# A change to a kernel

A Trainium2 kernel in raw Bass. Each change is traced through the code before it is run; then its result is given, and at the end why.

## The inputs

From the reference program:

~~~python
D_MODEL = 1024
BATCH = 1
SEQ = 256
DEPTH = 2
GRID_W = 64
CTX_LEN = 256
N_MIXERS = 2
N_HEADS = 16
N_KV_HEADS = 4
HEAD_DIM = D_MODEL // N_HEADS
GROUP = N_HEADS // N_KV_HEADS
Q_DIM = N_HEADS * HEAD_DIM
KV_DIM = N_KV_HEADS * HEAD_DIM
WINDOW = 128
BLOCK = 128
ROPE_THETA = 10000.0
ROPE_QUARTER = HEAD_DIM // 4
CONV_WIDTH = 3
D_FF = 2816
N_MOD = 9
RMS_EPS = 1e-6
NEG_INF = -1e30
HALF_STEP = 0.5
DEPTH_2 = 1
HEAD_DIM_2 = 64
ROPE_DIM = HEAD_DIM_2 // 4
ROPE_THETA_2 = 500000.0
NORM_EPS = 1e-6
ATTN_SCALE = HEAD_DIM_2 ** -0.5
NSA_HEADS = 8
NSA_GROUPS = 2
NSA_REP = NSA_HEADS // NSA_GROUPS
CMP_LEN = 32
CMP_STRIDE = 16
CMP_HIDDEN = 256
SEL_BLOCK = 64
SEL_TOPN = 8
WINDOW_2 = 512
WIN_QBLOCK = 128
NSA_QCHUNK = 64
MOBA_HEADS = 8
MOBA_BLOCK = 256
MOBA_TOPK = 3
MOBA_QCHUNK = 16
PAD_MULT = 256
D_FF_2 = ((-(-8 * D_MODEL // 3)) + 255) // 256 * 256
PLE_DIM = 256
IN_COLS = sum(IN_SPLITS)
IN_CUTS = tuple(int(c) for c in np.cumsum(IN_SPLITS)[:-1])
def setup_inputs(seed=0):
    out = dict(first_inputs(seed))
    for name, value in second_inputs(seed + 1).items():
        if name != "x":
            out[name + "_2"] = value
    return out
def setup_inputs(seed=0):
    import zlib
    import numpy as np
    out = dict(_drawn_inputs(seed))
    spreads = {}
    factors = {'attn_sink': 8.0,
     'nsa_q_gain_2': 7.18,
     'nsa_kc_gain_2': 8.0,
     'nsa_ks_gain_2': 8.0,
     'nsa_kw_gain_2': 8.0,
     'nsa_pe_k_2': 8.0,
     'nsa_pe_v_2': 3.951,
     'moba_q_gain_2': 7.178,
     'moba_k_gain_2': 8.0,
     'g_ple_2': 3.98}
    for name, (base, spread) in spreads.items():
        noise = np.random.default_rng([zlib.crc32(name.encode()), seed]).standard_normal(out[name].shape)
        drawn = base * np.exp(spread * noise) if base else spread * noise
        out[name] = __import__('jax').numpy.asarray(drawn.astype(out[name].dtype))
    for name, factor in factors.items():
        out[name] = (out[name] * factor).astype(out[name].dtype)
    return out
~~~

## The kernel

This version passes the check below. Parts that the changes do not touch are left out, as marked.

~~~python
from collections import namedtuple
from contextlib import ExitStack
import concourse.bass as bass
from concourse import mybir
F32 = mybir.dt.float32
F32R = mybir.dt.float32r
I32 = mybir.dt.int32
ALU = mybir.AluOpType
ACT = mybir.ActivationFunctionType
P = 128
D = 1024
NC = D // P
S = 256
# ... lines 14 to 16 left out
HID = max(FFN_HALVES)
assert sum(FFN_HALVES) * P == D_FF
N_MOD = 9
HD = 64
# ... lines 21 to 31 left out
X, Z = 0, 1
# ... lines 33 to 36 left out
def weight_units():
    units, first = [], {}
    def phase(name, ul, elems, src=None, at=0, cols=COLS[X]):
        first[name] = len(units)
# ... lines 41 to 81 left out
UNITS, FIRST = weight_units()
COUNT = {name: sum(u.phase == name for u in UNITS) for name in FIRST}
def phase_units(*names):
    return [u for name in names for u in range(FIRST[name], FIRST[name] + COUNT[name])]
# ... lines 86 to 108 left out
def build(nc, t, out, vec_at):
    pe, dve, act, sp, pool = nc.tensor, nc.vector, nc.scalar, nc.sync, nc.gpsimd
    mem = ExitStack()
    def sb(name, shape, dt=F32, stack=None):
        return (stack or mem).enter_context(nc.sbuf_tensor(name, list(shape), dt))
    def sem(name):
        return nc.alloc_semaphore(name)
# ... lines 116 to 119 left out
    ident, ones, head_ones, swap1 = (mats[:, j, :] for j in range(4))
# ... lines 121 to 126 left out
    sq = sb("sq", [P, 2, T2])
    ssum = sb("ssum", [P, 2, T2])
    tok = sb("tok", [P, 9])
    stats = sb("stats", [P, 5, 64])
# ... lines 131 to 137 stand in the diff
    ring = [gate_tmp[:, 0, :], gate_tmp[:, 1, :], prod[:, 0, :], prod[:, 1, :]]
    pair_slots = [gate_tmp, prod]
    b1 = ExitStack()
    h1 = [sb(f"h{j}", [P, NC, T2], F32R, b1) for j in range(2)]
# ... lines 142 to 150 stand in the diff
    kv_raw = sb("kv_raw", [P, 8 * S], F32, apart)
    sb("skip1", [P, NC, T2], F32, apart)
    q_raw = sb("q_raw", [P, NC, S], F32, apart)
    apart.close()
    hid1 = [sb(f"hid{j}", [P, HID, T2], F32R, b1) for j in range(2)]
# ... lines 156 to 182 left out
    dump = ps_s[:, 2:4, :].rearrange("p a n -> p (a n)")
# ... lines 184 to 212 left out
    def vec(name, j=0, n=1):
        a = vec_at[name] + j
        return vecs[:, a:a + n]
# ... lines 216 to 244 left out
    BESIDE = {
# ... lines 246 to 300 left out
    att1 = attention_plan(items1, hid1, 0, 0, [ps_g[:, 0:2, :]],
                          [gate_tmp[:], sq[:], q_flat[:, 0], q_flat[:, 1]],
                          [ps_s[:, 2:4, :], ps_g[:, 2:4, :]], [prod[:], ssum[:]])
    att2 = attention_plan(items2, hid2, len(items1) // 2, NC, [ps_g[:, 0:2, :]],
                          [t_[:, :, n:n + S] for n in (0, S) for t_ in (gate_tmp, sq)],
# ... lines 306 to 313 left out
    consts_in = sem("consts_in")
    x_in, ctx_in = sem("x_in"), sem("ctx_in")
    band_in, rope1_in = sem("band_in"), sem("rope1_in")
    p_there = sem("p_there")
# ... lines 318 to 334 stand in the diff
    ab_made = sem("ab_made")
    n_mult, n_shift, n_high, n_low, o_scaled, o_mult, o_added = (
        [sem(f"{n}_{s}") for s in "xz"]
        for n in ("n_mult", "n_shift", "n_high", "n_low", "o_scaled", "o_mult", "o_added"))
# ... lines 339 to 344 left out
        sem(n) for n in ("i_scores", "i_top", "i_max", "i_exp", "i_total", "i_sum", "i_normed", "i_turned", "i_copied",
                         "i_out", "i_half", "i_kept", "i_sink"))
    gn_hi, gn_lo = sem("gn_hi"), sem("gn_lo")
    roots_kept, gates_made, rooted, shift_kept, prod_made = (
        sem(n) for n in ("roots_kept", "gates_made", "rooted", "shift_kept", "prod_made"))
# ... lines 350 to 353 left out
        sem(n) for n in ("br_logits", "br_rooted", "br_sig", "br_turned", "br_copied", "br_made"))
    r_square, r_summed, r_var, r_std, r_rows, r_spread, r_normed = (
        sem(n) for n in ("r_square", "r_summed", "r_var", "r_std", "r_rows", "r_spread", "r_normed"))
    r_swapped, r_cos, r_sin, r_rotated = (sem(n) for n in ("r_swapped", "r_cos", "r_sin", "r_rotated"))
    c_first, c_hidden, c_turned, c_hid_c, c_second = (
        sem(n) for n in ("c_first", "c_hidden", "c_turned", "c_hid_c", "c_second"))
    kc_copied, vc_copied, kc_squared, kc_summed, kc_var, kc_std, kc_step, kc_swapped, kc_made = (
        sem(n) for n in ("kc_copied", "vc_copied", "kc_squared", "kc_summed", "kc_var", "kc_std", "kc_step",
                         "kc_swapped", "kc_made"))
    merge_a, merge_sum, merge_hi, merge_lo = (sem(n) for n in ("merge_a", "merge_sum", "merge_hi", "merge_lo"))
    p_hi, p_lo = sem("p_hi"), sem("p_lo")
    pair_mult, pair_added = sem("pair_mult"), sem("pair_added")
# ... lines 366 to 388 stand in the diff
            for g in MOD_OF.get(u - 3, ()):
                if g >= N_FIRST + 2:
                    sp.wait_ge(mod_step, 2 * (g - N_FIRST - 1))
                sp.dma_start(mod_raw[g % 2][:], t["w_mod"][g]).then_inc(mod_in[g % 2], 16)
        for pair in range(NC // 2):
            two = slice(2 * pair, 2 * pair + 2)
            sp.wait_ge(pair_added, pair + 1)
            sp.dma_start(out[:, two, :], x[:, two, 0:S]).then_inc(stored, 16)
        sp.wait_ge(stored, 16 * (NC // 2))
# ... lines 398 to 413 stand in the diff
        def sums(r, s):
            if r == 0:
                pe.wait_ge(consts_in, 48)
            pe.wait_ge(sq_added[s], added_ahead(r + 1, s))
            summed = [pair_of(ssum, s)[:, a, :] for a in range(2)]
# ... lines 419 to 421 left out
            for j in range(2):
                for n, part in enumerate(summed):
                    mm = pe.matmul(ps_s[:, s, S + j:S + j + 1], part[:, j * P:(j + 1) * P],
                                   ones[:, 0:1], start=(n == 0), stop=(n == len(summed) - 1))
            mm.then_inc(sums_done[s], 1)
        def spread_out(r, s):
            pe.wait_ge(rstd_made[s], r + 1)
            for j in range(2):
                mm = pe.matmul(ps_s[:, s, j * P:(j + 1) * P],
                               tok[:, 4 * s + 2 + j:4 * s + 3 + j].to_broadcast([P, P]), ident, start=True, stop=True)
            mm.then_inc(spread[s], 1)
# ... lines 433 to 437 left out
        def feature_unit(u, acts, kc, mt, ready=None, beside=None, one_bank=False):
            w = [w_[u % 2][:, 0:kc * mt * P].rearrange("p (k n) -> p k n", k=kc) for w_ in (w_hi, w_lo)]
            cs = SHIFTED if UNITS[u].phase[:3] == "gu3" else UNITS[u].cols
            for half in range(2):
# ... lines 442 to 444 left out
                for m in range(mt):
                    for k in range(half * kc // 2, (half + 1) * kc // 2):
# ... lines 447 to 450 left out
                        for n, (wp, ap) in enumerate(PARTS):
                            at = own_bank(u)[:, m, :] if one_bank else ps_g[:, 2 * (u % 2) + m, cs]
                            mm = pe.matmul(at, w[wp][:, k, m * P:(m + 1) * P], acts[ap][:, k, cs],
                                           start=(k == 0 and n == 0 and not (one_bank and m)),
                                           stop=(k == kc - 1 and n == 2 and (m == mt - 1 or not one_bank)))
                mm.then_inc(half_done if half == 0 else unit_done, 1)
        def token_unit(u, acts, beside=None):
# ... lines 458 to 460 left out
            for i in range(UNITS[u].cols.start // P, UNITS[u].cols.stop // P):
                for k in range(NC):
                    if beside is not None:
                        beside(i * NC + k)
                    for n, (wp, ap) in enumerate(PARTS):
                        mm = pe.matmul(ps_g[:, 2 * (u % 2) + i // 2, S * (i % 2):S * (i % 2) + S],
                                       acts[ap][:, k, i * P:(i + 1) * P], w[wp][:, k, :],
                                       start=(k == 0 and n == 0), stop=(k == NC - 1 and n == 2))
                    if k == NC // 2 - 1 and (i + 1) * P == UNITS[u].cols.stop:
                        mm.then_inc(half_done, 1)
            mm.then_inc(unit_done, 1)
        def feature_phase(name, acts, kc, mt, ready=None, beside=None):
            for n, u in enumerate(phase_units(name)):
                feature_unit(u, acts, kc, mt, ready if n == 0 else None,
                             None if beside is None else lambda at, n=n: beside(n, at))
        def root_at(i, sums_i, spread_i):
            def beside(n, at):
                if (n, at) == sums_i:
                    sums(sum_in(i), X)
                if (n, at) == spread_i:
                    spread_out(sum_in(i), X)
            return beside
        def norms_at(s, o, sums_o, spread_o, i, sums_i, spread_i):
            def beside(n, at):
                if (n, at) == sums_o:
                    sums(sum_out(o), s)
                if (n, at) == spread_o:
                    spread_out(sum_out(o), s)
                if (n, at) == sums_i:
                    sums(sum_in(i), s)
                if (n, at) == spread_i:
                    spread_out(sum_in(i), s)
# ... lines 493 to 518 left out
        def conv():
# ... lines 520 to 523 left out
            feature_phase("conv_outx", hid1, NC, 2, lambda k: pe.wait_ge(half_lo, b + k // 2 + 1))
# ... lines 525 to 531 left out
        def attention(a):
# ... lines 533 to 540 left out
            def turn_probs(t_):
# ... lines 542 to 544 left out
                for h in range(2):
                    it = a.items[2 * t_ + h]
                    pe.wait_ge(i_normed, 2 * (a.b + t_) + h + 1)
                    for k in range(-(-it.n // P)):
                        w = min(P, it.n - k * P)
                        mm = pe.transpose(a.turned[t_ % banks][0:w, h, k * P:(k + 1) * P],
                                          a.scores[t_ % len(a.scores)][:, h, k * P:k * P + w], ident)
                mm.then_inc(i_turned, 1)
            def outputs(t_):
# ... lines 554 to 559 left out
                for k in range(last):
                    for h in range(2):
                        it = a.items[2 * t_ + h]
                        mm = pe.matmul(ps_s[it.half * HD:(it.half + 1) * HD, a.closed[2 * t_] % 2,
# ... lines 564 to 566 left out
                mm.then_inc(i_out, 1)
# ... lines 568 to 599 left out
        def branch_matmuls():
            pe.wait_ge(gn_lo, 1)
            for k in range(NC):
                for n, (wp, ap) in enumerate(PARTS):
                    mm = pe.matmul(ps_s[0:24, 2, 0:S], gn[wp][:, k * 24:(k + 1) * 24], h2[ap][:, k, :],
                                   start=(k == 0 and n == 0), stop=(k == NC - 1 and n == 2))
            mm.then_inc(br_logits, 1)
        def branch_turn():
            pe.wait_ge(br_sig, 1)
            for qt in range(2):
                mm = pe.transpose(ps_s[:, 3, qt * 24:(qt + 1) * 24], gate_t[:, qt * P:(qt + 1) * P], ident[0:24, 0:24])
            mm.then_inc(br_turned, 1)
        def sum_rows(pairs):
            for pair in pairs:
                pe.wait_ge(r_square, pair + 1)
                for j in (2 * pair, 2 * pair + 1):
                    g = 32 * (j % 4)
                    mm = pe.matmul(ps_s[g:g + 32, 0, 0:S], to_row[:, j // 4, :],
                                   ring[pair % 4][:, S * (j % 2):S * (j % 2) + S],
                                   start=(j < 4), stop=(j + 4 >= NT))
            mm.then_inc(r_summed, 1)
        def compress(kv):
# ... lines 622 to 625 left out
            for jp in range(16):
                g = 32 * (jp % 4)
                mm = pe.matmul(ps_s[g:g + 32, 1, 0:S], flat[:, kv, jp, :], compress_w(kv, jp),
                               start=(jp < 4), stop=(jp >= 12))
            mm.then_inc(c_first, 1)
        BANKS = (2, 3, 0)
        def spread_rows(pairs, normed_before):
# ... lines 633 to 635 left out
            for n, pair in enumerate(pairs):
                for j in (2 * pair, 2 * pair + 1):
                    mm = pe.matmul(ps_s[:, BANKS[n], S * (j % 2):S * (j % 2) + S], from_row[:, j, :], rows[:],
                                   start=True, stop=True)
                mm.then_inc(r_spread, 1)
# ... lines 641 to 647 left out
        def turn_hidden():
            pe.wait_ge(c_hidden, 2)
            for kv in range(2):
                for m in range(2):
                    a = 30 * (2 * kv + m)
                    mm = pe.matmul(ps_s[:, 1, a:a + 30], hid_t[:, kv, m * P:(m + 1) * P], vec("add_groups", 0, 30),
                                   start=True, stop=True)
            mm.then_inc(c_turned, 1)
        def compress_second():
# ... lines 657 to 661 left out
            for g in range(2):
                for m in range(2):
                    mm = pe.matmul(ps_s[0:15, 1, S + g * HD:S + (g + 1) * HD], hid_c[:, 1, m, g * 15:g * 15 + 15],
                                   vec("cw2_v", m * HD, HD), start=(m == 0), stop=(m == 1))
            mm.then_inc(c_second, 1)
# ... lines 667 to 714 left out
        def up_phase():
            for u in phase_units("w_up"):
                w = [w_[u % 2][:].rearrange("p (k n) -> p k n", k=NC) for w_ in (w_hi, w_lo)]
                for src in range(2):
# ... lines 719 to 723 left out
                    for m in range(2):
                        for k in range(4):
                            for n, (wp, ap) in enumerate(PARTS):
                                mm = pe.matmul(ps_g[:, 2 * (u % 2) + m, src * S:(src + 1) * S],
                                               w[wp][:, 4 * src + k, m * P:(m + 1) * P], hid2[ap][:, 4 * src + k, :],
                                               start=(k == 0 and n == 0), stop=(k == 3 and n == 2))
                    mm.then_inc(half_done if src == 0 else unit_done, 1)
        def ple():
# ... lines 732 to 735 left out
            for pair in range(NC // 2):
                for m in (2 * pair, 2 * pair + 1):
                    for k in range(2):
                        for n, (wp, ap) in enumerate(PARTS):
                            mm = pe.matmul(proj[pair][:, S * (m % 2):S * (m % 2) + S], w[wp][:, k, m * P:(m + 1) * P],
                                           p_r[ap][:, k, :], start=(k == 0 and n == 0), stop=(k == 1 and n == 2))
                if pair == 2:
                    mm.then_inc(half_done, 1)
            mm.then_inc(unit_done, 1)
            root = root_at(8, (0, 2), (0, 14))
            for u in phase_units("ple_gate"):
                feature_unit(u, h2, NC, 2, normed(8, X) if UNITS[u].ul == 0 else None,
                             lambda at, n=UNITS[u].ul: root(n, at), one_bank=True)
        sums(sum_in(0), X)
        first_mods()
        ffn(0, 0, h1, hid1)
        conv()
        ffn(1, 2, h1, hid1)
        ffn(2, 3, h1, hid1)
        attn_layer()
        rstd(sum_out(4), X)
        ffn(3, 5, h1, hid1)
# ... lines 758 to 760 left out
        feature_phase("w_out", h2, NC, 2, lambda k: pe.wait_ge(merge_lo, k // 2 + 1))
        ffn(4, 7, h3, hid2)
        ple()
    def vector_program():
# ... lines 765 to 794 stand in the diff
                cols = slice(n * half, (n + 1) * half)
                dve.wait_ge(hi_made, 2 * u + n + 1)
                dve.tensor_tensor(w_lo[u % 2][:, cols], w_raw[u % 2][:, cols], w_hi[u % 2][:, cols].bitcast(F32),
                                  ALU.subtract).then_inc(lo_made, 1)
        def low_split(u):
            low_half(u, 0)
            low_half(u, 1)
        def low_ahead(u):
            low_half(u + 3, 0)
        def low_put_off(u):
            if grows(u + 2):
                low_ahead(u - 1)
            low_half(u + 2, 1)
            low_ahead(u)
        def mod_products(g):
# ... lines 810 to 812 left out
            if n:
                dve.wait_ge(mod_step, 2 * n - 1)
            product(w, g, X, dump).then_inc(mod_step, 1)
            product(w, g, Z, w).then_inc(mod_step, 1)
        def root(r, s):
            var, rstd = tok[:, 4 * s:4 * s + 2], tok[:, 4 * s + 2:4 * s + 4]
            dve.wait_ge(sums_done[s], r + 1)
            dve.tensor_scalar(var, ps_s[:, s, S:S + 2], 1.0 / D, EPS, ALU.mult, ALU.add).then_inc(var_made[s], 1)
# ... lines 821 to 824 left out
        def mods_there(layer, k):
            needed = 2 * ((layer * N_MOD + k + 1) * NC - N_FIRST)
            if needed > 0:
                dve.wait_ge(mod_step, needed)
        def root_out(o, s):
# ... lines 830 to 834 left out
            if o == 4:
# ... lines 836 to 839 left out
                dve.tensor_tensor(h1[1][:, :, shift_cols], mod_at(layer, k)[:, :, 0:1].to_broadcast([P, NC, 2]),
                                  h1[0][:, :, shift_cols].bitcast(F32), ALU.subtract).then_inc(shift_lo, 1)
# ... lines 842 to 846 left out
        def scale_in(i):
# ... lines 848 to 870 left out
        def in_mult(i, s, p):
            if p == 0:
                dve.wait_ge(spread[s], sum_in(i) + 1)
            if p >= 2:
                dve.wait_ge(n_low[s], 4 * i + p - 1)
            dve.tensor_tensor(slot(p, s), x[:, 2 * p:2 * p + 2, COLS[s]], spread_of(s),
                              ALU.mult).then_inc(n_mult[s], 1)
        def in_low(i, s, h, p):
            two = slice(2 * p, 2 * p + 2)
            dve.wait_ge(n_high[s], 4 * i + p + 1)
            dve.tensor_tensor(h[1][:, two, COLS[s]], slot(p, s), h[0][:, two, COLS[s]].bitcast(F32),
                              ALU.subtract).then_inc(n_low[s], 1)
# ... lines 883 to 900 left out
        def beside(code, o, i, s, h):
            if "v" in code:
                root_out(o, s)
            out_pairs(o, s, [int(c) for c in code if c.isdigit()])
            if "V" in code:
                root_in(i, s)
            for p in range(4):
                if "abcd"[p] in code:
                    in_pair(i, s, h, p)
# ... lines 910 to 914 left out
        def turn_of(u, hid=None, keep_off=False):
# ... lines 916 to 919 left out
            if ph[:3] in ("gu3", "gu4"):
# ... lines 921 to 923 left out
                if ph[2] == "3":
                    dve.tensor_copy(stats[:, j, 0:2], ps_g[:, 2 * j:2 * j + 2, S]).then_inc(shift_kept, 1)
                    dve.wait_ge(shift_kept, ROOTED[u] + 1)
                dve.tensor_tensor(gate_tmp[:, j, cs], ps_g[:, 2 * j, cs], roots, ALU.mult).then_inc(rooted, 1)
                dve.tensor_tensor(prod[:, j, cs], ps_g[:, 2 * j + 1, cs], roots, ALU.mult).then_inc(evac, 1)
# ... lines 929 to 952 left out
            elif ph == "dn4a" or ph[:2] == "dn" and ph[3] == "b":
# ... lines 954 to 957 left out
                dve.tensor_tensor(d, d, ps_g[:, 2 * j, cs], ALU.add).then_inc(evac, 1)
            elif ph == "w_out":
                d = x[:, 2 * ul:2 * ul + 2, 0:S]
                dve.wait_ge(unit_done, u + 1)
                dve.tensor_tensor(d, d, ps_g[:, 2 * j:2 * j + 2, 0:S], ALU.add).then_inc(evac, 1)
# ... lines 963 to 1001 left out
        def window(us, codes, o, i, s, hid=None):
            beside(codes[0], o, i, s, h1)
            for u, code in zip(us, codes[1:], strict=True):
                turn_of(u, hid)
                beside(code, o, i, s, h1)
                low_ahead(u)
# ... lines 1008 to 1075 left out
        def attn_layer():
# ... lines 1077 to 1095 left out
            dve.tensor_scalar(vec("neg_sink", 0, 16), vec("sink", 0, 16), -1.0, None, ALU.mult).then_inc(neg_made, 1)
# ... lines 1097 to 1133 left out
        BANKS = (2, 3, 0)
# ... lines 1135 to 1155 left out
        def projections():
# ... lines 1157 to 1203 left out
            dve.scalar_tensor_tensor(kc, kc, vec("kc_gain"), kc_tmp, ALU.mult, ALU.mult).then_inc(kc_step, 1)
# ... lines 1205 to 1246 left out
        def ple():
# ... lines 1248 to 1251 left out
            for u in phase_units("ple_gate"):
                ul = UNITS[u].ul
                two = slice(2 * ul, 2 * ul + 2)
# ... lines 1255 to 1261 left out
                low_half(u + 2, 1)
                low_ahead(u)
        def split_p():
            dve.wait_ge(p_hi, 1)
            dve.tensor_tensor(p_r[1][:], p_in, p_r[0][:].bitcast(F32), ALU.subtract).then_inc(p_lo, 1)
        def last_of(name):
            return phase_units(name)[-1]
# ... lines 1269 to 1291 stand in the diff
        window(phase_units("conv_cux"), BESIDE["cux"], 0, 1, Z)
        turns(phase_units("conv_cuz"))
        dve.wait_ge(conv_step, 2 * len(CONV))
        turns(phase_units("conv_b"), hid1)
        turns(phase_units("conv_outx"))
        window(phase_units("conv_outz"), BESIDE["outz"], 1, 2, X)
        window(phase_units("gu1ax"), BESIDE["gux"], 1, 2, Z, hid1)
        ffn_units(1, hid1)
        window(phase_units("dn1bz"), BESIDE["dnz"], 2, 3, X)
        window(phase_units("gu2ax"), BESIDE["gux"], 2, 3, Z, hid1)
        ffn_units(2, hid1)
        window(phase_units("dn2bz"), BESIDE["dnz"], 3, 4, X)
# ... lines 1304 to 1313 left out
        ffn_units(3, hid1, last_off=True)
# ... lines 1315 to 1332 left out
    def scalar_program():
        def high_half(u, n):
            if u < len(UNITS):
                half = UNITS[u].elems // 2
                cols = slice(n * half, (n + 1) * half)
                if n == 0:
                    act.wait_ge(raw_in[u % 2], 16 * (u // 2 + 1))
                if u >= 2:
                    act.wait_ge(half_done if n == 0 and not grows(u) else unit_done, u - 1)
                act.activation(w_hi[u % 2][:, cols], w_raw[u % 2][:, cols], ACT.Copy).then_inc(hi_made, 1)
        def high_split(u):
            high_half(u, 0)
            high_half(u, 1)
        def high_ahead(u):
            high_half(u + 3, 0)
        def high_put_off(u):
            if grows(u + 2):
                high_ahead(u - 1)
            high_half(u + 2, 1)
            high_ahead(u)
        def squares(r, s, p, src):
            if p == 0 and r:
                act.wait_ge(sums_done[s], r)
            into = pair_of(ssum if p == 0 else sq, s)
            if p == 3 and r in LAST_APART[s] and r % 2 == 0:
                into = last_squares(r, s)
            elif p >= 2:
                act.wait_ge(sq_added[s], added_ahead(r, s) + p - 1)
# ... lines 1361 to 1381 stand in the diff
            act.activation(var, var, ACT.Sqrt).then_inc(std_made[s], 1)
        def sqrt_ready():
            act.activation(tok[:, 8:9], tok[:, 8:9], ACT.Sqrt)
        def scaled(o, s, p):
            if p >= 2:
                act.wait_ge(o_added[s], 4 * o + p - 1)
            for a in range(2):
                ins = act.activation(slot(p, s)[:, a, :], y[:, 2 * p + a, COLS[s]], ACT.Copy,
# ... lines 1390 to 1401 left out
            squares(sum_out(o) + 1, s, p, x)
            if p < 2:
                scaled(o, s, p + 2)
# ... lines 1405 to 1411 stand in the diff
                for a in range(2):
                    c = 2 * p + a
                    ins = act.activation(slot(p, s)[:, a, :], slot(p, s)[:, a, :], ACT.Identity,
                                         bias=mod_at(layer, k)[:, c, s:s + 1], scale=ab[:, 0, c, s:s + 1])
                ins.then_inc(n_shift[s], 1)
                act.wait_ge(n_shift[s], 4 * i + p + 1)
            act.activation(h[0][:, 2 * p:2 * p + 2, COLS[s]], slot(p, s), ACT.Copy).then_inc(n_high[s], 1)
        def unrooted_high(i, p):
            for c in (2 * p, 2 * p + 1):
                ins = act.activation(UNROOTED[i][0][:, c, 0:S], x[:, c, 0:S], ACT.Copy, scale=unrooted_scale(i, c))
            ins.then_inc(n_high[X], 1)
        def pairs_beside(code, o, i, s, h):
# ... lines 1424 to 1428 left out
            for p in range(4):
                if "abcd"[p] in code:
# ... lines 1431 to 1436 left out
        def beside(code, o, i, s, h):
            root_beside(code, o, i, s, False)
            pairs_beside(code, o, i, s, h)
# ... lines 1440 to 1445 left out
        def back_and_in(o, i):
            sqrt_ready()
            if i == 5:
                layer, k, n = IN[5]
                act.activation(h1[0][:, :, shift_cols], mod_at(layer, k)[:, :, 0:1].to_broadcast([P, NC, 2]),
                               ACT.Copy).then_inc(shift_hi, 1)
# ... lines 1452 to 1465 left out
        def turn_of(u, hid=None, keep_off=False):
# ... lines 1467 to 1474 left out
            elif ph[:3] == "gu4":
                act.wait_ge(rooted, ROOTED[u] + 1)
                act.activation(gate_tmp[:, j, cs], gate_tmp[:, j, cs], ACT.Silu).then_inc(gate_made, 1)
            elif ph[:2] == "gu" or ph[:7] == "conv_cu":
# ... lines 1479 to 1481 left out
                act.activation(gate_tmp[:, j, cs], ps_g[:, 2 * j, cs],
                               ACT.Silu if ph[:2] == "gu" else ACT.Copy).then_inc(gate_made, 1)
            elif ph[:2] == "dn" and ph[3] == "a" and ph != "dn4a":
                act.wait_ge(unit_done, u + 1)
                act.activation(y[:, ul, cs], ps_g[:, 2 * j, cs], ACT.Copy).then_inc(evac, 1)
            elif ph[:8] == "conv_out" or ph == "attn_o":
                act.wait_ge(unit_done, u + 1)
                act.activation(y[:, 2 * ul:2 * ul + 2, cs], ps_g[:, 2 * j:2 * j + 2, cs],
                               ACT.Copy).then_inc(evac, 1)
            elif ph[:7] == "attn_kv":
                act.wait_ge(unit_done, u + 1)
                if ul == 0:
                    act.activation(k_raw[:, :, cs], ps_g[:, 2 * j:2 * j + 2, cs], ACT.Copy).then_inc(evac, 1)
                else:
                    act.activation(v_tok1[:, 2 * s:2 * s + 2, :], ps_g[:, 2 * j + s, :].rearrange("p (a n) -> p a n", a=2),
                                   ACT.Copy).then_inc(evac, 1)
# ... lines 1498 to 1501 left out
            elif ph == "attn_q":
                act.wait_ge(unit_done, u + 1)
                act.activation(q_raw[:, 2 * ul:2 * ul + 2, :], ps_g[:, 2 * j:2 * j + 2, 0:S],
                               ACT.Copy).then_inc(evac, 1)
# ... lines 1506 to 1524 left out
            if ph[:2] == "gu":
# ... lines 1526 to 1529 left out
                act.activation(hid[0][:, ul, cs], prod[:, j, cs], ACT.Copy).then_inc(half_hi, 1)
            elif ph[:7] == "conv_cu":
                act.wait_ge(evac, u + 1)
                act.activation(y[:, ul, cs], wide[:, j, s, 1:S + 1], ACT.Copy,
                               scale=vec("conv_w", NC + ul)).then_inc(conv_mid, 1)
            elif ph == "conv_b":
                act.wait_ge(evac, u + 1)
                act.activation(hid[0][:, 2 * ul:2 * ul + 2, :], prod[:], ACT.Copy).then_inc(half_hi, 1)
# ... lines 1538 to 1550 left out
        def window(us, codes, o, i, s, hid=None):
            if "v" in codes[0] + codes[1]:
                sqrt_ready()
            beside(codes[0], o, i, s, h1)
            for u, code in zip(us, codes[1:], strict=True):
                turn_of(u, hid)
                root_beside(code, o, i, s, True)
                pairs_beside(code, o, i, s, h1)
                high_ahead(u)
        def attention(a, behind=None):
# ... lines 1561 to 1573 left out
            def copy_turned(t_):
# ... lines 1575 to 1579 left out
                act.activation(a.probs[t_ % 2][0:w, :, 0:m], a.turned[t_ % len(a.turned)][0:w, :, 0:m],
                               ACT.Copy).then_inc(i_copied, 1)
            def keep_high(t_):
                it = a.items[2 * t_ + 1]
                if it.close:
                    act.wait_ge(i_out, a.b + t_ + 1)
                    act.activation(a.hid[0][:, it.tile, 0:S], ps_s[:, a.closed[2 * t_ + 1] % 2, 0:S],
                                   ACT.Copy).then_inc(i_half, 1)
# ... lines 1588 to 1596 left out
        def attn_layer():
            act.wait_ge(mod_step, 2 * mods_by(FIRST["attn_kvx"]))
# ... lines 1599 to 1636 left out
        def projections():
# ... lines 1638 to 1648 left out
            act.activation(gn[0], gate_n[:], ACT.Copy).then_inc(gn_hi, 1)
# ... lines 1650 to 1665 left out
            act.activation(branch, ps_s[:, 3, 0:48].rearrange("p (q n) -> p q n", q=2),
                           ACT.Copy).then_inc(br_copied, 1)
# ... lines 1668 to 1678 left out
            act.activation(hid_t[:, 0, :], ps_s[:, 1, 0:S], ACT.Copy).then_inc(c_hidden, 1)
# ... lines 1680 to 1682 left out
            act.activation(hid_t[:, 1, :], ps_s[:, 1, 0:S], ACT.Copy).then_inc(c_hidden, 1)
# ... lines 1684 to 1686 left out
            act.activation(hid_c[:].rearrange("p k m n -> p (k m n)"), ps_s[:, 1, 0:120],
                           ACT.Silu).then_inc(c_hid_c, 1)
            turn_of(c[1])
            act.wait_ge(c_second, 1)
            act.activation(kc, ps_s[:, 1, KC], ACT.Copy).then_inc(kc_copied, 1)
            act.activation(v_cmp, ps_s[0:15, 1, S:S + 2 * HD], ACT.Copy).then_inc(vc_copied, 1)
# ... lines 1693 to 1699 left out
        def beside_gates(step_):
            for n, u in enumerate(D_UNITS):
                if 0 < n < len(D_UNITS) - 1:
                    if step_ == step_by(n, 2 * NC):
                        turn_of(u)
                    if step_ == step_by(n + 1, NC):
                        high_ahead(u)
        def sigmoids(ul):
            for tiles in (slice(2 * ul, 2 * ul + 2), slice(NC + 2 * ul, NC + 2 * ul + 2)):
                ins = act.activation(gates[:, tiles, :], gates[:, tiles, :], ACT.Sigmoid)
            ins.then_inc(gates_made, 1)
        def up_phase():
            for u in phase_units("w_up"):
                ul = UNITS[u].ul
                high_half(u + 2, 1)
# ... lines 1715 to 1717 left out
                act.activation(h2[0][:, 2 * ul:2 * ul + 2, :], merged, ACT.Copy).then_inc(merge_hi, 1)
                high_ahead(u)
        def last_of(name):
            return phase_units(name)[-1]
        def ffn_units(f, hid, last_off=False):
# ... lines 1723 to 1734 stand in the diff
        window(phase_units("conv_cux"), BESIDE["cux"], 0, 1, Z)
        turns(phase_units("conv_cuz"))
        turns(phase_units("conv_b"), hid1)
        turns(phase_units("conv_outx"))
        window(phase_units("conv_outz"), BESIDE["outz"], 1, 2, X)
        window(phase_units("gu1ax"), BESIDE["gux"], 1, 2, Z, hid1)
        ffn_units(1, hid1)
        window(phase_units("dn1bz"), BESIDE["dnz"], 2, 3, X)
        window(phase_units("gu2ax"), BESIDE["gux"], 2, 3, Z, hid1)
        ffn_units(2, hid1)
        window(phase_units("dn2bz"), BESIDE["dnz"], 3, 4, X)
# ... lines 1746 to 1749 left out
        ffn_units(3, hid1, last_off=True)
# ... lines 1751 to 1764 left out
        act.activation(p_r[0][:], p_in, ACT.Copy).then_inc(p_hi, 1)
# ... lines 1766 to 1769 left out
    def pool_program():
        def add(r, s, p):
# ... lines 1772 to 1776 left out
            pool.tensor_tensor(ssum[:, s, :], ssum[:, s, :], sq[:, s, :], ALU.add).then_inc(sq_added[s], 1)
# ... lines 1778 to 1780 left out
        def window(codes, o, s, per_pair):
            for n, code in enumerate(codes):
                if per_pair and n and n % per_pair == 0:
                    add(sum_out(o), Z, n // per_pair - 1)
                for c in code:
                    if c.isdigit():
                        add(sum_out(o) + 1, s, int(c))
# ... lines 1788 to 1813 left out
def _units(w, kc, cols):
    import numpy as np
    K, N = w.shape
    assert K == kc * P and N % cols == 0
    return np.ascontiguousarray(w.reshape(kc, P, N // cols, cols).transpose(2, 1, 0, 3)
                                .reshape(N // cols, P, kc * cols))
# ... lines 1820 to 1827 left out
def layout(i):
# ... lines 1829 to 1869 left out
    t["mats"] = np.ascontiguousarray(np.stack([eye, np.ones((P, P), f32), head_ones, swap1], axis=1))
    to_row, from_row = np.zeros((P, 4, 32), f32), np.zeros((P, 14, P), f32)
    for j in range(14):
        for half in range(2):
            n = slice(half * HD, (half + 1) * HD)
# ... lines 1875 to 1881 left out
    ang = np.repeat(ang[:, :, None, :], 2, axis=2).reshape(S, HD)
    t["rope1"] = np.ascontiguousarray(np.stack([np.tile(np.cos(ang).T, (2, 1)), np.tile(np.sin(ang).T, (2, 1))], axis=1)).astype(f32)
    band = np.zeros((P, 2, T2), f32)
    for qt in range(2):
        off = np.abs(np.arange(S)[None, :] - (qt * P + np.arange(P))[:, None])
        band[:, qt, 0:S] = np.where(off <= 128, 0.0, NEG)
    t["band"] = band
# ... lines 1889 to 1896 stand in the diff
        for j in range(2):
            gu, dn = i["ffn_w_gu"][l, j], i["ffn_w_down"][l, j]
            t[f"gu{l}{j}"] = _units(_paired(gu[:, :D_FF], gu[:, D_FF:]), NC, 2 * P)
            t[f"dn{l}{j}a"] = _units(dn[:n0 * P], n0, P)
            t[f"dn{l}{j}b"] = _units(dn[n0 * P:], n1, P)
    cw = i["conv_w_in"][0]
    t["conv_cu"] = _units(_paired(cw[:, D:2 * D], cw[:, 2 * D:]), NC, 2 * P)
    t["conv_b"] = _units(cw[:, :D], NC, 2 * P)
    t["conv_out"] = _units(i["conv_w_out"][0], NC, 2 * P)
    wq = i["attn_w_qkv"][0]
    heads = [(tile // 4) * 8 + half * 4 + tile % 4 for tile in range(8) for half in range(2)]
    t["attn_q"] = _units(wq[:, :D].reshape(D, 16, HD)[:, heads].reshape(D, D), NC, 2 * P)
    t["attn_kv"] = _units(wq[:, D:], NC, 2 * P)
    t["attn_o"] = _units(i["attn_w_o"][0].reshape(16, HD, D)[heads].reshape(D, D), NC, 2 * P)
    tri = np.where(np.arange(P)[None, :] <= np.arange(P)[:, None], 0.0, NEG)
    blocks = [np.where(16 * np.arange(15)[None, :] + 31 <= (qt * P + np.arange(P))[:, None], 0.0, NEG) for qt in range(2)]
    t["causal"] = np.concatenate([np.zeros((P, P)), tri] + blocks, axis=1).astype(f32)
    t["positions"] = np.ascontiguousarray(i["positions_2"][0])
# ... lines 1915 to 1948 left out
~~~

## The check

Each version is built for the chip and then run in the instruction-level simulator with its race detector on. The run must end, and the outputs must be finite and agree with the reference within bounds. A version can fail by a data race, a semaphore race, a deadlock, NaN or inf, wrong values, a read of memory that it has not written, or a refusal by the build. The simulator fills memory that was never written with NaN and refuses most reads of bytes that still belong to an earlier tile. The race detector takes semaphore waits and drains, with what follows from them, as order. Queue order serves between TensorE's matmuls and transposes, except in the row-tile case below; on another engine it does not order a compute instruction's write after an earlier compute instruction's read, whatever the distance. It also counts as data races, when nothing orders them, two engines on one PSUM bank and 32-partition quadrant, reads included; two matmuls from different row tiles of one tiling mode into one bank and quadrant; and two Pool instructions in which different Q7 cores both read or both write the same 16 partitions, the cores being counted from each operand's start partition. A wait on an engine's compute instruction covers its earlier compute instructions. Most reads of SBUF or PSUM bytes last written under another tensor's name are refused, padding included.

## Change 1, to the kernel above

~~~diff
--- before.py
+++ after.py
@@ -131,7 +131,7 @@
     y = sb("y", [P, NC, T2])
     mod_raw = [sb(f"mod_raw{j}", [P, D]) for j in range(2)]
     mod_sb = sb("mod_sb", [P, N_MODS, 2])
-    cond = sb("cond", [P, NC, 2])
+    cond = sb("cond", [P, NC, 32])
     ab = sb("ab", [P, 2, NC, 2])
     ps_g = mem.enter_context(nc.psum_tensor("ps_g", [P, 4, 512], F32))
     ps_s = mem.enter_context(nc.psum_tensor("ps_s", [P, 4, 512], F32))
@@ -142,9 +142,8 @@
     wide = sb("wide", [P, 2, 2, S + 2], F32, b1)
     cond_b = sb("cond_b", [P, 2, D], F32, b1)
     early1 = ExitStack()
-    w_scale = [y[:].rearrange("p a (b n) -> p (a b) n", n=P).rearrange("p (m k) n -> p m k n", m=4),
-               sb("w_scale", [P, 4, NC, P], F32, early1)[:]]
-    w_shift = sb("w_shift", [P, NC, D], F32, early1)
+    w_first = [y[:].rearrange("p a (b n) -> p (a b) n", n=P).rearrange("p (m k) n -> p m k n", m=4)]
+    w_first += [sb(f"w_first{n}", [P, 4, NC, P], F32, early1)[:] for n in range(1, 4)]
     early1.close()
     apart = ExitStack()
     sb("skip0", [P, NC, T2], F32, apart)
@@ -318,17 +317,18 @@
     tables_in, cw1_in = sem("tables_in"), sem("cw1_in")
     stored = sem("stored")
     cond_in = sem("cond_in")
-    scale_in = [sem(f"scale_in{j}") for j in range(2)]
-    shift_in = [sem(f"shift_in{j}") for j in range(NC)]
+    first_in = [sem(f"first_in{j}") for j in range(4)]
     raw_in = [sem(f"raw_in{j}") for j in range(2)]
     mod_in = [sem(f"mod_in{j}") for j in range(2)]
     hi_made, lo_made = sem("hi_made"), sem("lo_made")
     half_done, unit_done, evac = sem("half_done"), sem("unit_done"), sem("evac")
     gate_made, half_hi, half_lo = sem("gate_made"), sem("half_hi"), sem("half_lo")
     cond_made = sem("cond_made")
-    mod_step, first_mod = sem("mod_step"), [sem(f"first_mod_{s}") for s in "xz"]
+    mod_step, cond_cleared = sem("mod_step"), sem("cond_cleared")
     by_pe, copied_by_pe, first_turned = sem("by_pe"), sem("copied_by_pe"), sem("first_turned")
     first_kept = sem("first_kept")
+    first_rows = [ssum[:, Z, :], sq[:, Z, :]]
+    first_tiles = [slice(NC, NC + 4), slice(NC + 4, 2 * NC), slice(0, 4), slice(4, NC)]
     sq_made, sq_added, sums_done, var_made, std_made, rstd_made, spread = (
         [sem(f"{n}_{s}") for s in "xz"]
         for n in ("sq_made", "sq_added", "sums_done", "var_made", "std_made", "rstd_made", "spread"))
@@ -366,23 +366,19 @@
     def sync_program():
         for dst, src in ((vecs[:], t["vecs"]), (mats[:], t["mats"]), (swap2[:], t["swap2"])):
             sp.dma_start(dst, src).then_inc(consts_in, 16)
-        sp.dma_start(cond_b[:], t["cond"].partition_broadcast(P)).then_inc(cond_in, 16)
-        def shifts(a, b):
-            for g in range(a, b):
-                sp.dma_start(w_shift[:, g, :], t["w_mod"][g]).then_inc(shift_in[g], 16)
         def weights(u):
             unit = UNITS[u]
             if u >= 2:
                 sp.wait_ge(lo_made, 2 * (u - 2) + 2)
             sp.dma_start(w_raw[u % 2][:, 0:unit.elems], t[unit.src][unit.at]).then_inc(raw_in[u % 2], 16)
         sp.dma_start(x[:, :, 0:S], t["x"]).then_inc(x_in, 16)
-        sp.dma_start(w_scale[0], t["w_scale"][0]).then_inc(scale_in[0], 16)
-        shifts(0, 4)
-        sp.dma_start(w_scale[1], t["w_scale"][1]).then_inc(scale_in[1], 16)
+        for n in range(4):
+            sp.dma_start(w_first[n], t["w_first"][n]).then_inc(first_in[n], 16)
         weights(0)
-        shifts(4, NC)
         sp.dma_start(x[:, :, S:T2], t["ctx"]).then_inc(ctx_in, 16)
-        for u in range(1, len(UNITS)):
+        weights(1)
+        sp.dma_start(cond_b[:], t["cond"].partition_broadcast(P)).then_inc(cond_in, 16)
+        for u in range(2, len(UNITS)):
             weights(u)
             if u - 3 in MOD_OF and UNITS[u - 3].phase == "gu3b":
                 sp.wait_ge(i_kept, NC)
@@ -398,16 +394,19 @@
     def tensor_program():
         def first_mods():
             pe.wait_ge(cond_made, 1)
-            for n in range(2):
-                pe.wait_ge(scale_in[n], 16)
+            for n in range(4):
+                pe.wait_ge(first_in[n], 16)
                 for k in range(NC):
-                    mm = pe.matmul(ps_g[0:2, n, :], cond[:, k, :], w_scale[n][:, :, k, :],
-                                   start=(k == 0), stop=(k == NC - 1))
+                    g = 32 * (k % 4)
+                    mm = pe.matmul(ps_g[g:g + 32, n % 2, :], cond[:, k, :], w_first[n][:, :, k, :],
+                                   start=(k < 4), stop=(k >= 4))
                 mm.then_inc(by_pe, 1)
                 pe.wait_ge(copied_by_pe, n + 1)
+                if n >= 2:
+                    pe.wait_ge(first_kept, n)
                 for m in range(4):
-                    mm = pe.transpose(ps_g[:, 2 + n, 2 * m:2 * m + 2], ring[n][0:2, m * P:(m + 1) * P],
-                                      ident[0:2, 0:2])
+                    mm = pe.matmul(ps_g[:, 2 + n % 2, 2 * m:2 * m + 2], first_rows[n % 2][:, m * P:(m + 1) * P],
+                                   vec("add_groups", 0, 2), start=True, stop=True)
                 mm.then_inc(first_turned, 1)
                 if n == 0:
                     spread_out(sum_in(0), X)
@@ -765,30 +764,31 @@
         def product(w, g, s, into):
             return dve.tensor_tensor_reduce(into, w, cond_b[:, s, :], 1.0, b_mod[:, g, s:s + 1],
                                             ALU.mult, ALU.add, mod_sb[:, g, s:s + 1])
-        def first_products(tiles, s):
-            for g in tiles:
-                if s == X:
-                    dve.wait_ge(shift_in[g], 16)
-                    if g:
-                        dve.wait_ge(first_mod[X], g)
-                product(w_shift[:, g, :], g, s, dump if s == X else w_shift[:, g, :]).then_inc(first_mod[s], 1)
-        def first_scales(n):
-            tiles = slice(NC + 4 * n, NC + 4 * n + 4)
+        def first_part(n):
+            tiles = first_tiles[n]
             dve.wait_ge(first_turned, n + 1)
-            dve.tensor_tensor(mod_sb[:, tiles, :], ps_g[:, 2 + n, 0:8].rearrange("p (m s) -> p m s", s=2),
+            dve.tensor_tensor(mod_sb[:, tiles, :], ps_g[:, 2 + n % 2, 0:8].rearrange("p (m s) -> p m s", s=2),
                               b_mod[:, tiles, :], ALU.add).then_inc(first_kept, 1)
-        def first_mods():
+        def first_norm():
             dve.memset(tok[:, 8:9], 1.0).then_inc(first_kept, 1)
             dve.wait_ge(consts_in, 48)
             root(sum_in(0), X)
-            dve.wait_ge(cond_made, 2)
-            first_products(range(4), X)
-            first_scales(0)
-            low_split(0)
-            first_products(range(4, NC), X)
-            first_scales(1)
+            first_part(0)
+            first_part(1)
             dve.wait_ge(first_kept, 3)
             first_scale_of_norm()
+            in_mult(0, X, 0)
+            in_mult(0, X, 1)
+            first_part(2)
+            first_part(3)
+            low_half(0, 0)
+            in_low(0, X, h1, 0)
+            in_mult(0, X, 2)
+            in_low(0, X, h1, 1)
+            low_half(0, 1)
+            in_mult(0, X, 3)
+            in_low(0, X, h1, 2)
+            in_low(0, X, h1, 3)
         def low_half(u, n):
             if u < len(UNITS):
                 half = UNITS[u].elems // 2
@@ -1269,23 +1269,15 @@
         def ffn_units(f, hid, last_off=False):
             turns(phase_units(*[n for n in (f"gu{f}az", f"gu{f}a", f"dn{f}a", f"gu{f}b", f"dn{f}bx", f"dn{f}b")
                                 if n in FIRST]), hid, last_off)
+        dve.memset(cond[:], 0.0).then_inc(cond_cleared, 1)
         dve.memset(wide[:, :, :, 0:1], 0.0).then_inc(pads_made, 1)
         dve.memset(wide[:, :, :, S + 1:S + 2], 0.0).then_inc(pads_made, 1)
         dve.wait_ge(x_in, 16)
-        first_mods()
-        beside("abcd", None, 0, X, h1)
+        first_norm()
         low_split(1)
         low_half(2, 0)
-        dve.wait_ge(ctx_in, 16)
-        first_products((2, 3), Z)
-        dve.wait_ge(first_mod[Z], 2)
-        for n, u in enumerate(phase_units("gu0ax")):
-            turn_of(u, hid1)
-            beside(BESIDE["first"][n + 1], None, 0, Z, h1)
-            if n < 3:
-                first_products(((4, 5), (6, 7), (0, 1))[n], Z)
-                dve.wait_ge(first_mod[Z], 2 * n + 4)
-            low_ahead(u)
+        window(phase_units("gu0ax"), BESIDE["first"], None, 0, Z, hid1)
+        dve.wait_ge(cond_made, 2)
         ffn_units(0, hid1)
         window(phase_units("dn0bz"), BESIDE["dnz"], 0, 1, X)
         dve.wait_ge(pads_made, 2)
@@ -1361,21 +1353,25 @@
             act.activation(into, src[:, 2 * p:2 * p + 2, COLS[s]], ACT.Square).then_inc(sq_made[s], 1)
         def first_mods():
             act.wait_ge(consts_in, 48)
-            act.activation(cond[:], vec("cond", 0, 2 * NC).rearrange("p (k s) -> p k s", s=2),
+            act.wait_ge(cond_cleared, 1)
+            act.activation(cond[:, :, 0:2], vec("cond", 0, 2 * NC).rearrange("p (k s) -> p k s", s=2),
                            ACT.Silu).then_inc(cond_made, 1)
-            act.wait_ge(cond_in, 16)
-            act.activation(cond_b[:], cond_b[:], ACT.Silu).then_inc(cond_made, 1)
             act.wait_ge(x_in, 16)
             for p in range(4):
                 squares(sum_in(0), X, p, x)
             act.wait_ge(first_kept, 1)
             sqrt_ready()
             root(sum_in(0), X)
-            for n in range(2):
+            for n in range(4):
                 act.wait_ge(by_pe, n + 1)
-                act.activation(ring[n][0:2, :], ps_g[0:2, n, :], ACT.Copy).then_inc(copied_by_pe, 1)
-                if n == 0:
-                    high_split(0)
+                if n >= 2:
+                    act.wait_ge(first_turned, n - 1)
+                act.activation(first_rows[n % 2], ps_g[:, n % 2, :], ACT.Copy).then_inc(copied_by_pe, 1)
+            high_half(0, 0)
+            for p in range(4):
+                if p == 2:
+                    high_half(0, 1)
+                taken_in(0, X, h1, p)
         def root(r, s):
             var = tok[:, 4 * s:4 * s + 2]
             act.wait_ge(var_made[s], r + 1)
@@ -1405,7 +1401,7 @@
         def taken_in(i, s, h, p):
             act.wait_ge(n_mult[s], 4 * i + p + 1)
             if i == 0:
-                act.wait_ge(first_mod[s], NC)
+                act.wait_ge(first_kept, 5)
             if i < 6:
                 layer, k, n = IN[i]
                 act.wait_ge(ab_made, 2 * i + 1)
@@ -1723,12 +1719,13 @@
             turns(phase_units(*[n for n in (f"gu{f}az", f"gu{f}a", f"dn{f}a", f"gu{f}b", f"dn{f}bx", f"dn{f}b")
                                 if n in FIRST]), hid, last_off)
         first_mods()
-        beside("abcd", None, 0, X, h1)
         high_split(1)
         act.wait_ge(ctx_in, 16)
         for p in range(4):
             squares(sum_in(0), Z, p, x)
         high_half(2, 0)
+        act.wait_ge(cond_in, 16)
+        act.activation(cond_b[:], cond_b[:], ACT.Silu).then_inc(cond_made, 1)
         window(phase_units("gu0ax"), BESIDE["first"], None, 0, Z, hid1)
         ffn_units(0, hid1)
         window(phase_units("dn0bz"), BESIDE["dnz"], 0, 1, X)
@@ -1889,8 +1886,9 @@
     t["x"] = np.ascontiguousarray(_fmajor(i["x"][0]))
     t["ctx"] = np.ascontiguousarray(_fmajor(i["ctx"][0]))
     t["cond"] = np.ascontiguousarray(np.stack([i["c"][0], i["c_ctx"]]))
-    t["w_scale"] = np.ascontiguousarray(
-        _units(i["w_mod"][0][:, D:2 * D], NC, P).reshape(2, 4, P, NC, P).transpose(0, 2, 1, 3, 4))
+    t["w_first"] = np.ascontiguousarray(np.concatenate(
+        [_units(i["w_mod"][0][:, n * D:(n + 1) * D], NC, P).reshape(2, 4, P, NC, P).transpose(0, 2, 1, 3, 4)
+         for n in (1, 0)]))
     t["w_mod"] = np.ascontiguousarray(np.concatenate([i["w_mod"][n].T for n in range(2)]).reshape(-1, P, D))
     n0, n1 = FFN_HALVES
     for l in range(2):
~~~

### Trace

1. The diff, hunk by hunk.
 - `cond` grows from `[P, NC, 2]` to `[P, NC, 32]`.
 - `w_scale`/`w_shift` become `w_first[0..3]`; entry 0 views `y`.
 - Semaphores: `first_in[4]` and `cond_cleared` arrive; `scale_in`, `shift_in`, `first_mod` go. `first_rows` names `ssum[:, Z, :]`, `sq[:, Z, :]`; `first_tiles` names mod tiles.
 - Sync: four `w_first` DMAs; `cond_b` loads after `weights(1)`.
 - PE: four rounds over `ps_g` banks 0/1 by quadrant, then matmuls with `add_groups` into banks 2/3.
 - DVE: `first_part`, `first_norm` with interleaved norm steps; memset of `cond`; `window` for gu0ax; the `ctx_in` wait goes.
 - ACT: write of `cond[:, :, 0:2]`, four copies, interleaved `taken_in`; `cond_b` Silu moves.
 - `taken_in` waits `first_kept` 5; `layout` builds `t["w_first"]`.

2. Space. The old early tensors held 4·8·128·4 = 16 KiB plus 8·1024·4 = 32 KiB. The new ones hold 3·16 = 48 KiB, so `early1` is unchanged. `cond` adds 8·30·4 = 960 bytes per partition. The total cannot be formed from the printed lines; growth is small.

3. Are all 32 columns of `cond` defined when PE loads them? DVE runs `dve.memset(cond[:], 0.0).then_inc(cond_cleared, 1)`; ACT waits `cond_cleared, 1`, writes columns 0:2, and raises `cond_made`. PE waits `cond_made, 1`. The zero columns and the values are both ordered before the load, which rules out NaN from columns 2 to 31.

4. The first matmuls. For n=0, k=0..3 write partitions 0, 32, 64, 96 of bank 0 with `start`; k=4..7 return to the same quadrants without it. Would one start clear another group? The Trainium skill's PSUM page makes the clear cover a bank by the written quadrants, so each quadrant is its own group. K is 128 throughout, so there is a single row tile; different column tiles may share a bank. `by_pe` rides on k=7, and matmuls complete in program order. All 128 rows of the bank are therefore written before ACT copies them.

5. Data layout. `_units` gives (8, P, 1024); the reshape and transpose give (2, P, 4, NC, P); concatenating n=1 and n=0 gives four parts, scale first. `first_tiles` is 8:12, 12:16, 0:4, 4:8, in agreement. The moving operand `w_first[n][:, :, k, :]` is [P, 4, 128], 512 columns. Rows g and g+1 hold partial sums for x and z. The second matmul has stationary [128,128], moving [128,2], output [128,2]. Does `add_groups` add row g+c into column c? Its filling is left out; `turn_hidden` uses 30 columns of it over the four 32-row groups in the same way, which fits, and rows g+2 to g+31 are zeros in any case. The constants are covered by PE's `consts_in, 48` in `sums`.

6. Reuse over n.
 - n=2 overwrites bank 0: PE has already waited `copied_by_pe, 1`. n=3 overwrites bank 1 after `copied_by_pe, 2`.
 - ACT rewrites `first_rows[0]` at n=2 after `first_turned, 1`, and `first_rows[1]` at n=3 after `first_turned, 2`.
 - `first_kept` counts memset 1, part 0 → 2, part 1 → 3, part 2 → 4, part 3 → 5. PE reuses bank 2 after 2 and bank 3 after 3, when DVE has read the earlier contents.
 No two engines meet on a bank here.

7. Do `first_rows` collide with squares? The X squares use `pair_of(..., X)`; where `last_squares` lies is left out. Even so ACT's first copy follows `root`, whose `var_made` follows `sums_done`, hence Pool's adds and PE's sums. The Z squares then overwrite `ssum[:, Z]`: ACT has waited `first_kept, 5` in `taken_in`, which follows `first_turned` 4, hence the last PE read. Both sides close.

8. Deadlock walk. PE n=0 needs ACT's copy, which follows `root`; DVE issues its root before `first_part(0)`. PE then spreads after `rstd_made`. PE n=2 needs `first_kept` 2, from part 0, whose `first_turned` 1 is already given. DVE's `in_mult(0, X, 0)` needs the spread issued at n=0. Parts 2 and 3 get `first_turned` 3 and 4. ACT then does `high_half(0, 0)`, `taken_in` 0 (n_mult 1, kept 5) and 1 (n_mult 2).
 DVE does `low_half(0, 0)` (hi_made 1), `in_low` 0 (n_high 1), `in_mult` 2 (n_low 1), `in_low` 1 (n_high 2), `low_half(0, 1)` (hi_made 2), issued by ACT before `taken_in` 2. `taken_in` 2 has n_mult 3 already; `in_mult` 3 waits n_low 2; then `in_low` 2 and 3 follow. Every wait has its producer ahead.

9. Next users of the PSUM banks. Unit 0 takes banks 0 and 1, whose last copies PE has waited for. Unit 1 takes banks 2 and 3, last read by `first_part(3)`; DVE issues unit 0's `low_half` and the `in_low` steps after it. `feature_unit`'s own waits are left out, but it needs those products.

10. Removed `dve.wait_ge(ctx_in, 16)`: is DVE's read of the ctx half of `x` still ordered? `in_mult` at p=0 waits `spread[Z]`, which follows `rstd_made`, `sums_done`, `sq_added` and the Z squares; ACT waits `ctx_in, 16` before those. The chain replaces the wait.

11. `cond_b`. The sync queue issues its DMA before `weights(2)`, which waits `lo_made` 2. ACT's Silu comes after `high_half(2, 0)`, which needs PE's unit 0; unit 0 needs nothing of `cond_b`. DVE waits `cond_made, 2` only after the gu0ax window. Does a turn there call `mod_products`? The tail of `turn_of` and `MOD_OF` are left out; no printed line shows such a use.

12. `window` replaces a hand loop with the same turn, beside, `low_ahead` order; it adds `beside(codes[0])`. ACT's window already used that entry of the same table. Its text is left out. `u - 3 in MOD_OF` at u=1 tested -2, so starting at 2 drops nothing visible.

13. Overlays. `hid1` covers the `w_first` bytes. Its first writes follow unit 0's matmuls, after PE's last weight read; the result is written under `hid1` before it is read. `y` takes part 0 in its own name.

14. Weighing. No fault follows from a printed line. The riskiest access is ACT's reuse of `ssum[:, Z, :]` and `sq[:, Z, :]`, closed by `act.wait_ge(first_turned, n - 1)` and then `first_kept, 5`. Residual doubt is the hidden `MOD_OF` and `BESIDE["first"]`. The forecast is a pass.

Verdict before the run: it passes the check (chance of passing: 85 in 100).

### Result

The version passed the check. It also gave the right result on a Trainium2 chip.

## Why change 1 passed

A near version failed with a data race:

~~~text
PsumBankConflict: PSUM bank conflict (core 0): PE WRITE(ps_g) and the earlier DVE READ(ps_g) both use PSUM bank 2, partitions 0-31, and nothing orders them: the earlier instruction is DVE instruction #7 and engine PE is only synchronized with DVE instructions through #6.
Prior Instruction I-16618 : DVE TensorTensor wait:S[first_turned]>=1 out=[dt.float32@mod_sb_set+16:[[288, 128], [1, 8]]] in=[dt.float32@ps_g_set+1024:[[2048, 128], [1, 8]], dt.float32@vecs_set+32:[[911, 128], [1, 8]]] op=AluOpType.add  update:S[first_kept]++1
[cut]
~~~

From that version to this one:

~~~diff
--- before.py
+++ after.py
@@ -403,6 +403,8 @@
                 mm.then_inc(by_pe, 1)
                 pe.wait_ge(copied_by_pe, n + 1)
+                if n >= 2:
+                    pe.wait_ge(first_kept, n)
                 for m in range(4):
-                    mm = pe.matmul(ps_g[:, 2, 8 * n + 2 * m:8 * n + 2 * m + 2], first_rows[n % 2][:, m * P:(m + 1) * P],
+                    mm = pe.matmul(ps_g[:, 2 + n % 2, 2 * m:2 * m + 2], first_rows[n % 2][:, m * P:(m + 1) * P],
                                    vec("add_groups", 0, 2), start=True, stop=True)
                 mm.then_inc(first_turned, 1)
@@ -766,5 +768,5 @@
             tiles = first_tiles[n]
             dve.wait_ge(first_turned, n + 1)
-            dve.tensor_tensor(mod_sb[:, tiles, :], ps_g[:, 2, 8 * n:8 * n + 8].rearrange("p (m s) -> p m s", s=2),
+            dve.tensor_tensor(mod_sb[:, tiles, :], ps_g[:, 2 + n % 2, 0:8].rearrange("p (m s) -> p m s", s=2),
                               b_mod[:, tiles, :], ALU.add).then_inc(first_kept, 1)
         def first_norm():
~~~

The most fragile place is the second set of matmuls on TensorE: round by round it writes `ps_g` results that VectorE reads in `first_part(n)`. The passing version alternates banks with `ps_g[:, 2 + n % 2, ...]` and adds `if n >= 2: pe.wait_ge(first_kept, n)`.

`first_kept` is 1 after the `tok` memset, 2 after `first_part(0)` and 3 after `first_part(1)`. Round 1 goes to bank 3 while bank 2 may still be read. Round 2 returns to bank 2 after count 2, and round 3 to bank 3 after count 3.

The near version put every round in bank 2, at columns `8 * n` onward, with no such wait. The columns were disjoint but the bank was not. The message names the read: the TensorTensor with `wait:S[first_turned]>=1` at `ps_g_set+1024`, which is 2 × 512, the start of bank 2, hence `first_part(0)`. It names PE only as a writer. The write is likely round 1's matmul, since PE was ordered only through DVE #6, likely the root's result that `spread_out` waits for.

The deciding rule is in the message and the check: one bank and 32-partition quadrant, two engines, no order. The Trainium skill's PSUM page agrees: a TensorE write meeting a VectorE read there raises an error even at disjoint columns. The near version on a chip: not run.

The trace in hindsight. The forecast was right. Step 6 decided it: it counted `first_kept` as 1 to 5 and had PE reuse "bank 2 after 2 and bank 3 after 3", which are the lines the near version lacked. Steps 5, 7, 9, 11 and 12 leaned on left-out lines: the filling of `add_groups`, the place of `last_squares`, the waits in `feature_unit`, the tables `MOD_OF` and `BESIDE["first"]`. The pass settles these doubts for the simulated run, and the chip run gave the right result as well. Step 8 does not follow `act.wait_ge(ab_made, 2 * i + 1)`; its producer is likely in the left-out `first_scale_of_norm`, and the run ended without a deadlock.

To carry over. When a change has TensorE write PSUM round after round while VectorE reads earlier rounds, check order by bank and 32-partition quadrant, not by column: each return to a bank and quadrant needs order after the read that last used it, such as a wait on the count of that read or of a later VectorE compute instruction.
